# Short-convolution input projection: all three gate products of pairs 1 to 3 moved to the seven-product block scheme, block sums formed on GpSimd, bank and copy schedule rearranged

A Trainium2 kernel in raw Bass, reviewed for correctness before it was run.

## The reference

~~~python
import math
import jax, jax.numpy as jnp
from jax import lax
import numpy as np
D_MODEL = 1024
BATCH = 1
SEQ = 512
DEPTH = 2
CHUNK = 64
Q_BLOCK = 128
N_HEADS = 8
QK_NOPE_DIM = 128
QK_ROPE_DIM = 64
V_HEAD_DIM = 128
Q_LORA_RANK = 512
KV_LORA_RANK = 256
ROPE_THETA = 10000.0
MAX_POS_OFFSET = 16384
CONV_WIDTH = 3
D_FF = ((8 * D_MODEL // 3 + 255) // 256) * 256
RMS_EPS = 1e-6
N_MLA_LAYERS = (DEPTH + 1) // 2
N_CONV_LAYERS = DEPTH // 2
MLA_IN_DIM = Q_LORA_RANK + KV_LORA_RANK + QK_ROPE_DIM
kernel_name = "hybrid_mla_shortconv_swiglu_trunk"
def rms_norm(x, g):
    xf = x.astype(jnp.float32)
    y = xf * lax.rsqrt(jnp.mean(xf * xf, axis=-1, keepdims=True) + RMS_EPS)
    return (y * g.astype(jnp.float32)).astype(x.dtype)
def rope_tables(positions):
    inv_freq = 1.0 / (ROPE_THETA ** (jnp.arange(0, QK_ROPE_DIM, 2, dtype=jnp.float32) / QK_ROPE_DIM))
    ang = positions.astype(jnp.float32)[..., None] * inv_freq
    return jnp.cos(ang), jnp.sin(ang)
def apply_rope(x, cos, sin):
    xf = x.astype(jnp.float32)
    x1, x2 = jnp.split(xf, 2, axis=-1)
    out = jnp.concatenate([x1 * cos - x2 * sin, x1 * sin + x2 * cos], axis=-1)
    return out.astype(x.dtype)
def chunk_causal_mla_attention(q_n, q_r, k_n, k_r, v):
    bsz, seq, h, _ = q_n.shape
    nb = seq // Q_BLOCK
    scale = 1.0 / math.sqrt(QK_NOPE_DIM + QK_ROPE_DIM)
    qn_b = q_n.reshape(bsz, nb, Q_BLOCK, h, QK_NOPE_DIM).transpose(1, 0, 2, 3, 4)
    qr_b = q_r.reshape(bsz, nb, Q_BLOCK, h, QK_ROPE_DIM).transpose(1, 0, 2, 3, 4)
    k_chunk = jnp.arange(seq) // CHUNK
    def one_block(args):
        qn, qr, blk = args
        q_chunk = (blk * Q_BLOCK + jnp.arange(Q_BLOCK)) // CHUNK
        s = (jnp.einsum('bqhd,bkhd->bhqk', qn, k_n).astype(jnp.float32)
             + jnp.einsum('bqhd,bkd->bhqk', qr, k_r).astype(jnp.float32)) * scale
        mask = k_chunk[None, :] <= q_chunk[:, None]
        s = jnp.where(mask[None, None], s, jnp.float32(-1e30))
        p = jax.nn.softmax(s, axis=-1).astype(v.dtype)
        return jnp.einsum('bhqk,bkhd->bqhd', p, v)
    out = lax.map(one_block, (qn_b, qr_b, jnp.arange(nb)))
    return out.transpose(1, 0, 2, 3, 4).reshape(bsz, seq, h, V_HEAD_DIM)
def mla_mixer(h, positions, w_in, g_cq, g_ckv, w_uq, w_ukv, w_o):
    bsz, seq, _ = h.shape
    proj = h @ w_in
    c_q = proj[..., :Q_LORA_RANK]
    c_kv = proj[..., Q_LORA_RANK:Q_LORA_RANK + KV_LORA_RANK]
    k_r = proj[..., Q_LORA_RANK + KV_LORA_RANK:]
    c_q = rms_norm(c_q, g_cq)
    c_kv = rms_norm(c_kv, g_ckv)
    q = (c_q @ w_uq).reshape(bsz, seq, N_HEADS, QK_NOPE_DIM + QK_ROPE_DIM)
    q_n, q_r = q[..., :QK_NOPE_DIM], q[..., QK_NOPE_DIM:]
    kv = (c_kv @ w_ukv).reshape(bsz, seq, N_HEADS, QK_NOPE_DIM + V_HEAD_DIM)
    k_n, v = kv[..., :QK_NOPE_DIM], kv[..., QK_NOPE_DIM:]
    cos, sin = rope_tables(positions)
    q_r = apply_rope(q_r, cos[:, :, None, :], sin[:, :, None, :])
    k_r = apply_rope(k_r, cos, sin)
    attn = chunk_causal_mla_attention(q_n, q_r, k_n, k_r, v)
    return attn.reshape(bsz, seq, N_HEADS * V_HEAD_DIM) @ w_o
def short_conv_mixer(h, w_in, conv_w, w_out):
    bcx = h @ w_in
    b_gate = bcx[..., :D_MODEL]
    c_gate = bcx[..., D_MODEL:2 * D_MODEL]
    xp = bcx[..., 2 * D_MODEL:]
    u = c_gate * xp
    u_conv = lax.conv_general_dilated(
        u, conv_w[:, None, :].astype(u.dtype), window_strides=(1,),
        padding=[(CONV_WIDTH - 1, 0)], dimension_numbers=('NWC', 'WIO', 'NWC'),
        feature_group_count=D_MODEL)
    return (b_gate * u_conv) @ w_out
def swiglu(h, w_gate, w_up, w_down):
    return (jax.nn.silu(h @ w_gate) * (h @ w_up)) @ w_down
def setup_inputs(seed: int = 0) -> dict:
    key = jax.random.key(seed)
    ks = jax.random.split(key, 24)
    def w(k, shape, fan_in):
        return jax.random.normal(k, shape, jnp.float32) * (fan_in ** -0.5)
    def gain(k, shape):
        return 1.0 + 0.05 * jax.random.normal(k, shape, jnp.float32)
    x = jax.random.normal(ks[0], (BATCH, SEQ, D_MODEL), jnp.float32)
    offset = jax.random.randint(ks[1], (BATCH, 1), 0, MAX_POS_OFFSET, dtype=jnp.int32)
    positions = (offset + jnp.arange(SEQ, dtype=jnp.int32)[None, :]).astype(jnp.int32)
    L_a, L_b = N_MLA_LAYERS, N_CONV_LAYERS
    return {
        "x": x,
        "positions": positions,
        "mla_norm": gain(ks[2], (L_a, D_MODEL)),
        "mla_w_in": w(ks[3], (L_a, D_MODEL, MLA_IN_DIM), D_MODEL),
        "mla_g_cq": gain(ks[4], (L_a, Q_LORA_RANK)),
        "mla_g_ckv": gain(ks[5], (L_a, KV_LORA_RANK)),
        "mla_w_uq": w(ks[6], (L_a, Q_LORA_RANK, N_HEADS * (QK_NOPE_DIM + QK_ROPE_DIM)), Q_LORA_RANK),
        "mla_w_ukv": w(ks[7], (L_a, KV_LORA_RANK, N_HEADS * (QK_NOPE_DIM + V_HEAD_DIM)), KV_LORA_RANK),
        "mla_w_o": w(ks[8], (L_a, N_HEADS * V_HEAD_DIM, D_MODEL), N_HEADS * V_HEAD_DIM),
        "conv_norm": gain(ks[9], (L_b, D_MODEL)),
        "conv_w_in": w(ks[10], (L_b, D_MODEL, 3 * D_MODEL), D_MODEL),
        "conv_w": w(ks[11], (L_b, CONV_WIDTH, D_MODEL), CONV_WIDTH),
        "conv_w_out": w(ks[12], (L_b, D_MODEL, D_MODEL), D_MODEL),
        "ffn_norm": gain(ks[13], (DEPTH, D_MODEL)),
        "ffn_w_gate": w(ks[14], (DEPTH, D_MODEL, D_FF), D_MODEL),
        "ffn_w_up": w(ks[15], (DEPTH, D_MODEL, D_FF), D_MODEL),
        "ffn_w_down": w(ks[16], (DEPTH, D_FF, D_MODEL), D_FF),
        "final_norm": gain(ks[17], (D_MODEL,)),
    }
def reference(x, positions, mla_norm, mla_w_in, mla_g_cq, mla_g_ckv, mla_w_uq,
              mla_w_ukv, mla_w_o, conv_norm, conv_w_in, conv_w, conv_w_out,
              ffn_norm, ffn_w_gate, ffn_w_up, ffn_w_down, final_norm):
    h = x
    for i in range(DEPTH):
        j = i // 2
        if i % 2 == 0:
            h = h + mla_mixer(rms_norm(h, mla_norm[j]), positions, mla_w_in[j],
                              mla_g_cq[j], mla_g_ckv[j], mla_w_uq[j], mla_w_ukv[j], mla_w_o[j])
        else:
            h = h + short_conv_mixer(rms_norm(h, conv_norm[j]), conv_w_in[j],
                                     conv_w[j], conv_w_out[j])
        h = h + swiglu(rms_norm(h, ffn_norm[i]), ffn_w_gate[i], ffn_w_up[i], ffn_w_down[i])
    return rms_norm(h, final_norm)
_drawn_inputs = setup_inputs
def setup_inputs(seed=0):
    import zlib
    import numpy as np
    out = dict(_drawn_inputs(seed))
    spreads = {}
    factors = {'mla_norm': 3.256,
     'mla_g_cq': 5.611,
     'mla_g_ckv': 3.639,
     'ffn_norm': 3.196,
     'conv_norm': 4.398}
    for name, (base, spread) in spreads.items():
        noise = np.random.default_rng([zlib.crc32(name.encode()), seed]).standard_normal(out[name].shape)
        drawn = base * np.exp(spread * noise) if base else spread * noise
        out[name] = __import__('jax').numpy.asarray(drawn.astype(out[name].dtype))
    for name, factor in factors.items():
        out[name] = (out[name] * factor).astype(out[name].dtype)
    return out
~~~

## The kernel before

This version passed the check below.

Parts that the change does not touch are left out, as marked.

~~~python
from collections import Counter
from contextlib import ExitStack, contextmanager
import math
import numpy as np
import concourse.bass as bass
from concourse import mybir
F32 = mybir.dt.float32
F32R = mybir.dt.float32r
I32 = mybir.dt.int32
ALU = mybir.AluOpType
ACT = mybir.ActivationFunctionType
AX_X = mybir.AxisListType.X
ds = bass.ds
P = 128
SEQ = 512
TOK = SEQ // P
D = 1024
KD = D // P
HEADS, NOPE, ROPE, VDIM = 8, 128, 64, 128
QRANK, KVRANK = 512, 256
KQ, KKV = QRANK // P, KVRANK // P
D_FF = (8 * D // 3 + 255) // 256 * 256
KF = D_FF // P
CONV = 3
EPS = 1e-6
SCALE = 1.0 / math.sqrt(NOPE + ROPE)
HALF = ROPE // 2
SLOT = KD * 2 * P
PAIRS = HEADS // 2
UQ_N = KQ * 2 * (NOPE + ROPE)
UKV_N = KKV * 2 * (NOPE + VDIM)
LAST_K = [range(0, 8), range(8, 14), range(14, KF)]
PARTS_FIRST = [(0, 0), (0, 1), (1, 0), (1, 1), (0, 2), (2, 0), (1, 2), (2, 1), (2, 2)]
DOWN_ORDER = [PARTS_FIRST + [(3, 0), (3, 2), (3, 1)]] * 2
PART_N = [len(ks) * 2 * P for ks in LAST_K]
DOWN_SIZES = [[PART_N[i] for _, i in order] for order in DOWN_ORDER]
VEC_ROWS = [("mla_norm", KD), ("mla_g_cq", KQ), ("mla_g_ckv", KKV), ("ffn_norm0", KD), ("conv_norm", KD),
            ("ffn_norm1", KD), ("final_norm", KD), ("conv_w", CONV * KD)]
VEC = {}
for _name, _rows in VEC_ROWS:
    VEC[_name] = sum(r for _, r in VEC_ROWS[:len(VEC)])
N_VEC = sum(r for _, r in VEC_ROWS)
FREQ, SIGN, HALF_PI, HEAD_MASK = N_VEC, N_VEC + 1, N_VEC + 2, N_VEC + 3
N_COLS = N_VEC + 5
PT_STEP = 3 * P
QN, QR = 0, 2 * SEQ
KN = QR + SEQ
VV = KN + 2 * SEQ
PT = [VV + TOK * 2 * VDIM, VV + TOK * 2 * VDIM + TOK * PT_STEP + P]
MASK_K = PT[0]
MID_TILES = -(-(PT[1] + TOK * PT_STEP) // SEQ)
CKV = (HEADS - KKV) * SEQ
K_PAIRS = KD // 2
HT = SEQ // 2
BLOCK = K_PAIRS * P
X_B11, X_B12, X_B21, X_B22, X_T1, X_T2, X_T3, X_T4, X_FORMS = range(9)
X_PAIR = X_FORMS * HT
TILE_BYTES = SEQ * 4
PHASE = 256
PLACE = 32
SUMS_AT = [0, 6 * TILE_BYTES]
FORMS_AT = 12 * TILE_BYTES + PLACE
INNER_AT = FORMS_AT + 2 * K_PAIRS * X_PAIR * 4 + PHASE
INNER_HI_AT = PLACE
HELD = 5
MIXER_IN_AT = 2 * MID_TILES * TILE_BYTES + PLACE
MID_AT = [i * MID_TILES * TILE_BYTES + PLACE for i in range(2)]
TAIL_HI_AT, TAIL_LO_AT = ([FORMS_AT + n * TILE_BYTES for n in at] for at in ((10, 14, 2, 6), (12, 8, 4, 0)))
MIX_AT = INNER_AT + 2 * KD * TILE_BYTES
CONV_AT = HEAD_OUT_AT = (INNER_AT, INNER_AT + KD * TILE_BYTES)
SIN_AT, SQ_AT, *SECOND_AT, SOFTMAX_AT = (INNER_AT + (2 * KD + i) * TILE_BYTES for i in range(5))
ARENA = INNER_AT + KF * TILE_BYTES
INNER_TAIL_AT = [FORMS_AT + n * TILE_BYTES for n in (10, 18)]
DOWN_SUMS_AT = [FORMS_AT - PLACE + PHASE + n * TILE_BYTES for n in (26, 29)]
PI_BELOW = 3.1415925
ROUND = 1.5 * 2.0 ** 23
FIRST_K = ((0, 1), (1, 2), (2, 3), (3, 5), (5, KD))
FIRST_N = 3 * P
FIRST_PIECES = [(int(k0 >= 5), (k0 - 5 * (k0 >= 5)) * FIRST_N, (k1 - 5 * (k0 >= 5)) * FIRST_N) for k0, k1 in FIRST_K]
X_BY_ACT = 2
WARM_UP = 13
MASKED = -float(2.0 ** 93)
Q_BANKS, K_BANKS, V_BANKS, TURNED, HEAD_BANKS = (4, 5, 6), (1, 2), (4, 5), ((7, 0, 1, 3), (7, 0, 6, 0)), (3, 7)
LATENT_BANKS, KEY_BANK, CQ_BANKS = (4, 5), 6, (1, 2, 0, 3)
W_O_BANKS, DOWN_BANKS, CONV_OUT_BANKS = ((4, 5), (2, 6)), ((4, 5), (6, 7)), ((0, 1), (2, 3))
GATE_BANK, UP_BANK = 4, 0
LEFT_BANKS, HALF_BANKS = (4, 5, 7, 6), (7, 5)
ROUND_USES = dict(b0=5, b1=4, b2=3, b3=4, b4=2, b5=2, b6=2, b7=3)
PROB = [[h * 1280 + x for x in (0, 128, 384, 768)] for h in range(2)]
def two_pi_parts():
    rest, parts = 2 * math.pi, []
    for _ in range(2):
        exponent = math.floor(math.log2(rest))
        unit = 2.0 ** (exponent - 11)
# ... lines 95 to 97 left out
class Tally:
# ... lines 99 to 108 left out
    def loop(self, engine, rounds, **per):
# ... lines 110 to 115 left out
        self.here, self.per, self.i = Counter(), {}, None
def wait(engine, semaphore, count):
    if not (isinstance(count, int) and count == 0):
        engine.wait_ge(semaphore, count)
# ... lines 120 to 122 left out
def build(nc, x, head_in, positions, weights_in, out):
    with ExitStack() as ctx:
        def sb(name, cols, dt=F32):
            return ctx.enter_context(nc.sbuf_tensor(name, [P, cols], dt))
        def sem(name):
            return ctx.enter_context(nc.semaphore(name))
# ... lines 129 to 153 left out
        DOWN_SUMS = tuple(placed(n, at, 3 * BLOCK) for n, at in zip(("down_s_hi", "down_s_lo"), DOWN_SUMS_AT))
# ... lines 155 to 172 left out
        bank = [ctx.enter_context(nc.psum_tensor(f"bank{b}", [P, SEQ], F32)) for b in range(8)]
        A, MID, HEAD_OUT = (a_hi, a_lo), (mid_hi, mid_lo), (oo_hi, oo_lo)
        CONV_IN, INNER, X = (u_hi, u_lo), (inner_hi, inner_lo), (x_hi, x_lo)
        TAIL_FORMS = list(zip(tail_hi, tail_lo))
        LATENT = tuple(t[:, CKV:CKV + KKV * SEQ] for t in HEAD_OUT)
# ... lines 178 to 188 left out
            return slice(N_COLS + FIRST_K[i][0] * SEQ if i else 0, N_COLS + FIRST_K[i][1] * SEQ)
        def final_x(m):
            return raw[m // TOK][:, m % TOK * SEQ:(m % TOK + 1) * SEQ]
        top, bottom_ = cos[:, :], work[:, 3 * SEQ:4 * SEQ]
        def half_of(t, h):
            return t[:, h * HT:(h + 1) * HT]
        def y_half(j, half):
            return xT[:, j * D + half * SEQ:j * D + (half + 1) * SEQ]
        sums = work[:, 0:3 * BLOCK]
        rstd2 = tile(work, 3)
        mix_b, mix_y, mix_u = ([tile(mix, w + b) for b in range(2)] for w in (0, 2, 4))
        copies = [[t[:, g * HT:(g + 1) * HT] for t in (work[:, 5 * SEQ:6 * SEQ], acc, cos)] for g in range(2)]
        def gate_half(m, half):
            return work[:, (3 + m) * SEQ + half * HT:(3 + m) * SEQ + (half + 1) * HT]
        def gain(name, m):
            return vec[:, ds(m + VEC[name], 1)] if not isinstance(m, int) else vec[:, VEC[name] + m:VEC[name] + m + 1]
        SWAPPED = ((slice(0, ROPE), slice(ROPE, P)), (slice(ROPE, P), slice(0, ROPE)))
        OWN, OTHER = ([[slice(half + g * HALF, half + (g + 1) * HALF) for half in (0, ROPE)] for g in order] for order in ((0, 1), (1, 0)))
        def tap(t, m):
# ... lines 208 to 259 left out
        left_ready, right_ready = sem("left_ready"), sem("right_ready")
        out_stored = sem("out_stored")
        formed = [sem(f"formed{s}") for s in range(2)]
        sums_hi = [sem(f"sums_hi{s}") for s in range(2)]
        sums_split = [sem(f"sums_split{s}") for s in range(2)]
        product_done = {n: sem(f"product{n}_done") for n in (1, 2, 3, 5, 6)}
        product_copied = sem("product_copied")
        x_scaled, x_formed, x_hi_made, x_split = sem("x_scaled"), sem("x_formed"), sem("x_hi_made"), sem("x_split")
        inner_formed, inner_tail_high, inner_split = sem("inner_formed"), sem("inner_tail_high"), sem("inner_split")
        part_summed, u_made = sem("part_summed"), sem("u_made")
        mix_made = sem("mix_made")
        gate_scaled, result_added = sem("gate_scaled"), sem("result_added")
        inner_ready = sem("inner_ready")
        step = sem("step")
        own = sem("own")
        block = ctx.enter_context(nc.Block())
        @block.sync
        def _(sp):
            T = Tally()
            def load(s, c, n=SLOT, unused=False):
                k = T.add(f"slot{s}")
                if not unused:
                    wait(sp, w_split[s], k - 1)
                sp.dma_start(raw[s][:, 0:n].rearrange("p (o n) -> p o n", o=1),
                             weights_in[ds(c, 1), :, 0:n].rearrange("o p n -> p o n")).then_inc(raw_loaded[s], 16)
            def loads(c0, rounds, sizes):
                per = len(sizes)
                with T.loop(sp, rounds, slot0=per // 2, slot1=per // 2) as i:
# ... lines 288 to 308 left out
                load(c % 2, c, n)
            c = loads(6, PAIRS - 1, [UQ_N, UKV_N])
            c = loads(c, 2, [SLOT] * 2)
            for layer in range(2):
                c = loads(c, KF // 2, [SLOT] * 2)
                for k, n in enumerate(DOWN_SIZES[layer]):
                    load(k % 2, c + k, n)
                c += len(DOWN_SIZES[layer])
                if layer == 0:
                    c = loads(c, 8, [SLOT] * 2)
            for j in range(TOK - 1):
                sp.wait_ge(left_ready, j + 1)
                sp.wait_ge(right_ready, j + 1)
                sp.dma_start(out[j * P:(j + 1) * P, :], xT[:, j * D:(j + 1) * D]).then_inc(out_stored, 16)
            sp.wait_ge(left_ready, TOK)
            sp.dma_start(out[(TOK - 1) * P:, 0:SEQ], y_half(TOK - 1, 0)).then_inc(out_stored, 16)
            sp.wait_ge(out_stored, 16 * (TOK + 1))
        @block.gpsimd
        def _(pool):
            pool.wait_ge(piece_hi, 4)
            pool.dma_start(sin[:, :].bitcast(I32), positions.partition_broadcast(P)).then_inc(positions_loaded, 16)
            n = [0]
            def do(instruction):
                instruction.then_inc(own, 1)
                n[0] += 1
                pool.wait_ge(own, n[0])
            do(pool.memset(ident[:, :], 0.0))
            pool.affine_select(out=ident[:, :], in_=ident[:, :], compare_op=ALU.not_equal, fill=1.0, base=0,
                               pattern=[[-1, P]], channel_multiplier=1).then_inc(ident_made, 1)
            def add_query_squares(m):
                pool.wait_ge(squared, m + 1)
                if m > 1:
                    pool.wait_ge(query_squares_added, m - 1)
                pool.tensor_tensor(acc[:, :], acc[:, :], query_squares[m], ALU.add).then_inc(query_squares_added, 1)
            add_query_squares(1)
            seconds = [0]
            key, turned_key, part = tile(work, 0), tile(work, 1), tile(work, 2)
            pool.wait_ge(trig_done, 3)
            pool.wait_ge(drained[KEY_BANK], 1)
            do(pool.tensor_tensor(turned_key, key, cos[:, :], ALU.mult))
            for to, of in SWAPPED:
                do(pool.tensor_tensor(part[to, :], key[of, :], sin[of, :], ALU.mult))
            pool.tensor_tensor(turned_key, turned_key, part, ALU.add).then_inc(key_rotated, 1)
            for m in range(2, KQ):
                add_query_squares(m)
            pool.wait_ge(query_squares_added, KQ - 1)
            pool.wait_ge(query_mask, 2)
            pool.wait_ge(rotated, 1)
            for h in range(2):
                for rows in OWN[h]:
                    pool.tensor_copy(second[h][rows, :], tile(work, 5)[rows, :]).then_inc(second_ready, 1)
                    seconds[0] += 1
                    pool.wait_ge(second_ready, seconds[0])
            pool.wait_ge(key_mask, 2)
            for h in range(2):
                pool.wait_ge(key_ready, h + 1)
                rows = OTHER[h][0]
                pool.tensor_copy(tile(a_lo, KQ + KKV + h)[rows, :], mid_lo[rows, MASK_K:MASK_K + SEQ]).then_inc(key_masked, 1)
                pool.wait_ge(key_masked, h + 1)
            def split(s, n=SLOT):
                pool.wait_ge(hi_split[s], T.add(f"slot{s}") - 1)
                pool.tensor_tensor(w_lo[s][:, 0:n], raw[s][:, 0:n], w_hi[s][:, 0:n], ALU.subtract).then_inc(w_split[s], 1)
            T = Tally()
            T.add("slot0", 3)
            T.add("slot1", 3)
            split(0, UQ_N)
            T.add("rope")
            with T.loop(pool, PAIRS - 1, slot0=1, slot1=1, rope=1):
                split(1, UKV_N)
                pool.wait_ge(rope_ready, T.add("rope"))
                split(0)
            split(1)
        @block.tensor
        def _(pe):
            T = Tally()
            def open_bank(b):
                wait(pe, drained[b], T.add(f"b{b}") - 1)
            def taken(b):
                pe.wait_ge(drained[b], T.now(f"b{b}"))
            def product(o, lhs, rhs, start, stop):
                pe.matmul(o, lhs[0], rhs[0], start=start, stop=False, skip_group_check=True)
                pe.matmul(o, lhs[0], rhs[1], start=False, stop=False, skip_group_check=True)
                return pe.matmul(o, lhs[1], rhs[0], start=False, stop=stop, skip_group_check=True)
            def slot(s, c0):
                return w_hi[s][:, c0:c0 + P], w_lo[s][:, c0:c0 + P]
            def operand(buf, k):
# ... lines 395 to 397 left out
                return tile(buf[0], k), tile(buf[1], k)
            def chunk(s, banks, buf, ks=range(KD), first=True, last=True, ready=None, n0=0):
                pe.wait_ge(w_split[s], T.add(f"slot{s}"))
                if first:
                    for b in banks:
                        open_bank(b)
                k_tiles(s, banks, buf, ks, first, last, ready, n0).then_inc(chunk_done[s], 1)
            def k_tiles(s, banks, buf, ks, first, last, ready=None, n0=0):
                for n, k in enumerate(ks):
                    if ready is not None and buf is X:
                        pe.wait_ge(x_split, ready + k // 2 * 2 + 1)
                    elif ready is not None:
                        pe.wait_ge(operand_ready, ready + k + 1)
                    for m, b in enumerate(banks):
                        mm = product(bank[b][:, :], slot(s, ((n0 + n) * len(banks) + m) * P), operand(buf, k),
# ... lines 413 to 503 left out
            def scores():
# ... lines 505 to 507 left out
                for h in range(2):
                    pe.wait_ge(drained[Q_BANKS[h]], queries[h])
                    pe.wait_ge(drained[K_BANKS[h]], keys[h])
                    for qi in range(TOK):
                        L = (qi + 1) * P
# ... lines 513 to 659 left out
            def last_pair(s, b, ks, ends):
                pe.wait_ge(w_split[s], T.add(f"slot{s}"))
                if ks[0] == 0:
                    open_bank(b)
# ... lines 664 to 674 left out
                mm.then_inc(chunk_done[s], 1)
            def ffn(made, last=False):
                chunk(0, [0, 1], X, ready=T.now("x"))
                stat(4, KD)
                chunk(1, [2, 3], X)
                pe.wait_ge(x_split, T.add("x", 2 * K_PAIRS))
                with T.loop(pe, KF // 2 - 1, slot0=1, slot1=1, sums0=1, sums1=1, copied=6,
                            b0=1, b1=1, b2=1, b3=1, b4=1, b5=1, b6=1, b7=1):
# ... lines 683 to 688 left out
                last_tiles(1, plain1, LAST_K[1])
                pe.wait_ge(operand_ready, made + KF)
                pe.wait_ge(inner_split, T.add("inner_forms", K_PAIRS))
                winograd(0, 0, inner_block, DOWN_SUMS)
                chunk(1, plain0, INNER, LAST_K[0], True, False)
# ... lines 694 to 699 left out
                    last_pair(1, plain1[0], LAST_K[1], True)
                else:
                    chunk(1, plain1, INNER, LAST_K[0], True, False)
                    chunk(0, plain1, INNER, LAST_K[2], False, False)
                    last_tiles(1, plain1, LAST_K[1])
                return made + KF
            made = ffn(made)
            for pair in range(K_PAIRS):
                s = pair % 2
                chunk(s, [2, 3], A, ready=None if pair else made)
                if pair:
                    winograd(1 - s, UP_BANK, conv_block, in_turn=True)
                else:
                    stat(6, KD)
                    chunk(1, [0, 1], A)
                    pe.wait_ge(x_split, T.add("x", K_PAIRS))
                winograd(s, GATE_BANK, conv_block)
            made += KD
            for s, ks in ((0, range(6)), (1, range(2))):
                pe.wait_ge(w_split[s], T.add(f"slot{s}"))
                for b in CONV_OUT_BANKS[s]:
                    open_bank(b)
                k_tiles(s, CONV_OUT_BANKS[s], CONV_IN, ks, True, False, ready=made)
            k_tiles(0, CONV_OUT_BANKS[0], CONV_IN, range(6, KD), False, True, ready=made, n0=6).then_inc(chunk_done[0], 1)
            k_tiles(1, CONV_OUT_BANKS[1], CONV_IN, range(2, KD), False, True, n0=2).then_inc(chunk_done[1], 1)
            for s in range(2):
                chunk(s, CONV_OUT_BANKS[s], CONV_IN)
# ... lines 727 to 735 left out
            def turn_right(h):
                for j in range(2 * h, 2 * h + 2):
                    open_bank(j)
                for m in range(KD // 2, KD):
                    pe.wait_ge(weighted, m + 1 + (h if m == KD - 1 else 0))
                    for j in range(2 * h, 2 * h + 2):
                        c = (m - KD // 2) * P
# ... lines 743 to 763 left out
        def _(act):
            T = Tally()
# ... lines 766 to 932 left out
            def conv_scaled(k):
                if k > 1:
                    act.wait_ge(x_split, T.now("x") + k - 1)
                for h in range(2):
                    act.activation(tile(conv_form[k % 2], h), tile(xT, 2 * k + h), ACT.Copy, scale=gain("conv_norm", 2 * k + h)).then_inc(x_scaled, 1)
                T.add("scaled", 2)
            def conv_tail_hi(k):
                act.wait_ge(x_formed, T.add("formed_x"))
                act.activation(tail_hi[k][:, :], conv_form[k % 2][:, 2 * SEQ:X_PAIR], ACT.Copy).then_inc(x_hi_made, 1)
            def mixer_out(banks, norm):
                for pair in range(KD // 2):
                    x_operands(pair, banks[pair % 2], norm, lambda: split(pair % 2))
            def x_operands(k, banks, norm, split_next):
                buf, half = x_form[k % 2], X_PAIR // 2
                def part_hi(n):
                    cols = slice(k * X_PAIR + n * half, k * X_PAIR + (n + 1) * half)
                    act.activation(x_hi[:, cols], buf[:, n * half:(n + 1) * half], ACT.Copy).then_inc(x_hi_made, 1)
                if k < K_PAIRS - 1:
                    split_next()
                if k > 1:
                    act.wait_ge(x_split, T.now("x") + 2 * (k - 1))
                for h, b in enumerate(banks):
                    act.wait_ge(drained[b], T.add(f"b{b}"))
                    act.activation(tile(buf, h), tile(xT, 2 * k + h), ACT.Copy, scale=gain(norm, 2 * k + h)).then_inc(x_scaled, 1)
                act.wait_ge(x_scaled, T.add("scaled", 2))
                part_hi(0)
# ... lines 959 to 965 left out
                    T.add("x", 2 * K_PAIRS)
            def silu(m):
                act.wait_ge(gate_scaled, T.add("gated"))
                act.activation(tile(work, 3 + m), tile(work, 3 + m), ACT.Silu).then_inc(silu_done, 1)
            def blocks_hi(s):
                k = T.add(f"slot{s}")
                act.wait_ge(formed[s], T.add(f"formed{s}"))
                act.wait_ge(chunk_done[s], k - 1)
                act.activation(block_hi[s][:, :], raw[s][:, :], ACT.Copy).then_inc(hi_split[s], 1)
            def sums_hi_of(s, dst=None):
                act.activation((dst or s_hi[s])[:, :], sums, ACT.Copy).then_inc(sums_hi[s], 1)
            def copy(g, n):
                b = (GATE_BANK, UP_BANK)[g] + (n == 5)
                act.wait_ge(product_done[n], T.add(f"p{n}"))
                act.activation(copies[g][(1, 5, 6).index(n)], bank[b][:, 0:HT], ACT.Copy).then_inc(product_copied, 1)
            def copy_last(g, s):
                b = (GATE_BANK, UP_BANK)[g]
                act.wait_ge(drained[b + 2], T.add(f"b{b + 2}"))
                act.wait_ge(chunk_done[s], T.now(f"slot{s}"))
                act.activation(copies[g][0], bank[b][:, 0:HT], ACT.Copy).then_inc(drained[b], 1)
                T.add(f"b{b}")
            def inner_his(ms, ready):
                for m in ms:
                    if m > 1:
                        act.wait_ge(inner_ready, ready + m - 1)
                    take(tile(inner_hi, m), tile(inner, m))
            def gate(copy_first=False):
# ... lines 993 to 1016 left out
            def down_copy(n):
                act.wait_ge(product_done[n], T.add(f"p{n}"))
                act.activation(down_copies[n], bank[int(n == 5)][:, 0:HT], ACT.Copy).then_inc(product_copied, 1)
            def pair_squares(pair):
                for h in range(2):
                    act.wait_ge(result_added, T.add("result"))
# ... lines 1023 to 1079 left out
            def ffn(layer):
# ... lines 1081 to 1084 left out
                sums_hi_of(0)
                act.wait_ge(drained[1], T.add("b1"))
                for m in range(2):
                    act.activation(tile(work, 3 + m), tile(work, 3 + m), ACT.Silu).then_inc(silu_done, 1)
# ... lines 1089 to 1119 left out
            banks_used(dict(b6=1))
            def taps(m):
                for b in range(2):
                    act.wait_ge(u_made, m + b + 1)
                    act.activation(mix_y[b], mix_u[b], ACT.Copy, scale=tap(CONV - 1, m + b)).then_inc(taps_started, 1)
            def mixed_hi(m):
                for b in range(2):
                    act.wait_ge(mix_made, m + b + 1)
                    take(tile(u_hi, m + b), mix_b[b])
            blocks_hi(0)
            sums_hi_of(0)
            split(1)
            copy(0, 1)
            copy(0, 5)
            copy(0, 6)
            copy_last(0, 0)
            banks_used(dict(b0=1, b1=1, b2=1, b3=1, b5=1, b7=1))
            for pair in range(1, K_PAIRS):
                s = pair % 2
                blocks_hi(1 - s)
                sums_hi_of(1 - s)
                taps(2 * pair - 2)
                mixed_hi(2 * pair - 2)
                banks_used(dict(b2=1, b3=1))
                copy(1, 1)
                copy(1, 5)
                blocks_hi(s)
                sums_hi_of(s)
                copy(1, 6)
                copy_last(1, 1 - s)
                split(1 - s)
                copy(0, 1)
                copy(0, 5)
                copy(0, 6)
                copy_last(0, s)
                banks_used(dict(b1=1, b3=1, b5=1, b7=1))
            split(1)
            taps(KD - 2)
            mixed_hi(KD - 2)
            mixer_out(CONV_OUT_BANKS, "ffn_norm1")
            ffn(1)
            T.add("b7")
            def half_square(h):
                act.wait_ge(result_added, T.add("result"))
                if h == 0:
# ... lines 1165 to 1170 left out
            def right(j):
                act.wait_ge(token_scaled, j // 2 + 1)
                act.wait_ge(right_turned, j + 1)
                act.activation(y_half(j, 1), bank[j][:, :], ACT.Copy, scale=query_scale[:, j:j + 1]).then_inc(right_ready, 1)
            half_square(0)
            half_rms(0)
# ... lines 1177 to 1185 left out
        def _(v):
            T = Tally()
            def do(instruction):
                instruction.then_inc(step, 1)
                T.add("step")
            def settle():
                v.wait_ge(step, T.now("step"))
            def drain(b, instruction):
                instruction.then_inc(drained[b], 1)
                T.add(f"b{b}")
            def ready(instruction):
                instruction.then_inc(operand_ready, 1)
                T.add("operand")
            def all_ready():
                v.wait_ge(operand_ready, T.now("operand"))
            def landed(*banks):
                for b in banks:
                    v.wait_ge(drained[b], T.now(f"b{b}"))
            def done(s, before=0):
                v.wait_ge(chunk_done[s], T.now(f"slot{s}") - before)
            def split(s, n=SLOT):
# ... lines 1207 to 1451 left out
            def x_forms(k):
# ... lines 1453 to 1459 left out
                settle()
                v.tensor_tensor(t4, b21, t2, ALU.subtract).then_inc(x_formed, 1)
            def conv_forms(k):
                b11, b12, b21, b22, t1, t2, t3, t4 = (conv_form[k % 2][:, n * HT:(n + 1) * HT] for n in range(X_FORMS))
# ... lines 1464 to 1468 left out
                settle()
                v.tensor_tensor(t4, b21, t2, ALU.subtract).then_inc(x_formed, 1)
            def conv_tail_rest(k):
                v.wait_ge(x_hi_made, T.add("x"))
                v.tensor_tensor(tail_lo[k][:, :], conv_form[k % 2][:, 2 * SEQ:X_PAIR], tail_hi[k][:, :], ALU.subtract).then_inc(x_split, 1)
            def x_rest_of(k, n):
                half = X_PAIR // 2
                cols, own = slice(k * X_PAIR + n * half, k * X_PAIR + (n + 1) * half), slice(n * half, (n + 1) * half)
                v.wait_ge(x_hi_made, T.add("x"))
                v.tensor_tensor(x_lo[:, cols], x_form[k % 2][:, own], x_hi[:, cols], ALU.subtract).then_inc(x_split, 1)
            def mixer_out(all_banks, scale=None):
                for c in range(K_PAIRS):
# ... lines 1481 to 1496 left out
                    x_rest_of(c, 1)
            def forms(s):
                blocks = [raw[s][:, k * BLOCK:(k + 1) * BLOCK] for k in range(4)]
                s1, s2, s4 = (sums[:, k * BLOCK:(k + 1) * BLOCK] for k in range(3))
                a21, a11, a12, a22 = blocks
                v.wait_ge(raw_loaded[s], T.now(f"slot{s}") * 16)
                wait(v, sums_split[1 - s], T.now(f"sums{1 - s}"))
                do(v.tensor_tensor(s1, a21, a22, ALU.add))
                settle()
                do(v.tensor_tensor(s2, s1, a11, ALU.subtract))
                do(v.tensor_tensor(a21, a11, a21, ALU.subtract))
                settle()
                v.tensor_tensor(s4, a12, s2, ALU.subtract).then_inc(formed[s], 1)
            def forms_split(s, sums_of=None):
                v.wait_ge(hi_split[s], T.add(f"slot{s}") - 1)
                v.tensor_tensor(block_lo[s][:, :], raw[s][:, :], block_hi[s][:, :], ALU.subtract).then_inc(w_split[s], 1)
                hi, rest = sums_of or (s_hi[s], s_lo[s])
                v.wait_ge(sums_hi[s], T.add(f"sums{s}"))
                v.tensor_tensor(rest[:, :], sums, hi[:, :], ALU.subtract).then_inc(sums_split[s], 1)
            def plain_round():
                forms(0)
                done(0)
                inverse_rms(4)
                scaled(3, 0)
                scaled(4, 1)
                forms_split(0)
                forms(1)
                done(1)
# ... lines 1525 to 1528 left out
            def gate_times_rms(m, banks):
                landed(*banks)
                t = tile(work, 3 + m)
                v.tensor_tensor(t, t, rstd[:, :], ALU.mult).then_inc(gate_scaled, 1)
            def top_left(g, dst):
                v.wait_ge(product_copied, T.add("copied"))
                v.wait_ge(product_done[2], T.add("p2"))
                b = (GATE_BANK, UP_BANK)[g] + 2
                drain(b, v.tensor_tensor(dst(0, 0), bank[b][:, 0:HT], copies[g][0], ALU.add))
            def top_right(g, dst):
                v.wait_ge(product_copied, T.add("copied", 2))
                v.wait_ge(product_done[3], T.add("p3"))
                b = (GATE_BANK, UP_BANK)[g] + 1
                drain(b, v.tensor_tensor(dst(0, 1), bank[b][:, 0:HT], copies[g][2], ALU.add))
            def bottom(g, dst):
                done(g)
                b = (GATE_BANK, UP_BANK)[g]
# ... lines 1546 to 1554 left out
            def winograd_round(f, last=False):
                def up_half(m, half):
                    return inner[:, ds(f * SEQ + (m * SEQ + half * HT), HT)]
                forms_split(1)
# ... lines 1559 to 1644 left out
            def ffn(name):
# ... lines 1646 to 1688 left out
                def last_pair():
# ... lines 1690 to 1693 left out
                    v.wait_ge(w_split[0], T.now("slot0"))
                    v.wait_ge(sums_split[0], T.now("sums0"))
                    weigh(range(KD // 2))
                    split(1, PART_N[1])
# ... lines 1698 to 1701 left out
                    settle()
                    v.wait_ge(tile_summed, T.add("summed"))
                    add_scaled(DOWN_BANKS[1][0], KD - 2)
                    added()
                    weigh([KD - 2])
                    add_squares([tile(work, 4)])
                def next_forms():
                    v.wait_ge(sums_split[0], T.now("sums0"))
                    forms(0)
                split(1, PART_N[1])
# ... lines 1712 to 1732 left out
                if name:
                    conv_operands()
                else:
                    last_pair()
            clear_acc()
            mixer_out(W_O_BANKS)
            ffn("conv_norm")
            def u_half(m, half):
                return mix_u[m][:, half * HT:(half + 1) * HT]
            def corners(s):
                done(s)
                b = GATE_BANK
                v.wait_ge(drained[b], T.add(f"b{b}"))
                drain(b + 3, v.tensor_tensor(u_half(1, 0), bank[b + 3][:, 0:HT], copies[0][0], ALU.add))
                v.tensor_tensor(u_half(1, 1), copies[0][0], copies[0][1], ALU.add).then_inc(part_summed, 1)
                v.wait_ge(part_summed, T.add("parts"))
                for b in range(2):
                    v.tensor_tensor(mix_u[b], mix_u[b], mix_y[b], ALU.mult).then_inc(u_made, 1)
            def conv_mix(m):
                v.wait_ge(u_made, m + 2)
                for b in range(2):
                    v.wait_ge(taps_started, m + b + 1)
                    do(v.scalar_tensor_tensor(mix_y[b][:, 1:], mix_u[b][:, 0:SEQ - 1], tap(CONV - 2, m + b), mix_y[b][:, 1:], ALU.mult, ALU.add))
                settle()
                for b in range(2):
                    do(v.scalar_tensor_tensor(mix_y[b][:, 2:], mix_u[b][:, 0:SEQ - 2], tap(CONV - 3, m + b), mix_y[b][:, 2:], ALU.mult, ALU.add))
                settle()
                for b in range(2):
                    v.tensor_tensor(mix_b[b], mix_b[b], mix_y[b], ALU.mult).then_inc(mix_made, 1)
                v.wait_ge(mix_made, m + 2)
            def drained_part(tiles, b0, scale):
                for b in range(2):
                    drain(b0 + b, v.tensor_tensor(tiles[b], bank[b0 + b][:, :], scale, ALU.mult))
                landed(b0, b0 + 1)
            def b_half(m, half):
                return mix_b[m][:, half * HT:(half + 1) * HT]
            def corners_b(s):
                done(s)
                b = UP_BANK
                v.wait_ge(drained[b], T.add(f"b{b}"))
                do(v.tensor_tensor(b_half(1, 1), copies[1][0], copies[1][1], ALU.add))
                drain(b + 3, v.tensor_tensor(b_half(1, 0), bank[b + 3][:, 0:HT], copies[1][0], ALU.add))
                settle()
                landed(b + 1, b + 2, b + 3)
            def next_forms(s):
                for n in range(2):
                    wait(v, sums_split[n], T.now(f"sums{n}"))
                forms(s)
            forms(0)
            conv_tail_rest(3)
            done(0)
            forms_split(0)
            v.wait_ge(drained[6], T.add("b6"))
            do(v.reciprocal(rstd[:, :], rstd[:, :]))
            settle()
            do(v.tensor_tensor(rstd2, rstd[:, :], rstd[:, :], ALU.mult))
            settle()
            drained_part(mix_y, 2, rstd2)
            done(1)
            for b in range(2):
                drain(b, v.tensor_copy(mix_b[b], bank[b][:, :]))
            landed(0, 1)
            split(1)
            next_forms(0)
            top_left(0, u_half)
            top_right(0, u_half)
            for pair in range(1, K_PAIRS):
                s = pair % 2
                corners(1 - s)
                forms_split(1 - s)
                conv_mix(2 * pair - 2)
                done(s)
                drained_part(mix_y, 2, rstd2)
                mixed_rests(2 * pair - 2)
                next_forms(s)
                top_left(1, b_half)
                forms_split(s)
                top_right(1, b_half)
                corners_b(1 - s)
                split(1 - s)
                if pair < K_PAIRS - 1:
                    next_forms(s)
                top_left(0, u_half)
                top_right(0, u_half)
            corners(1)
            split(1)
            conv_mix(KD - 2)
            mixed_rests(KD - 2)
            clear_acc()
            mixer_out(CONV_OUT_BANKS, rstd[:, :])
            ffn(None)
            def half_result(h):
                t, x_last = (half_of(tile(buf, m), h) for buf, m in ((work, 1), (xT, KD - 1)))
                if h == 0:
# ... lines 1827 to 1855 left out
def columns(w, cols):
    return w.reshape(-1, P, w.shape[1])[:, :, cols].transpose(1, 0, 2).reshape(P, -1)
def block_order(chunk):
    a = chunk.reshape(P, K_PAIRS, 2, 2, P)
    return np.concatenate([a[:, :, k, m].reshape(P, -1) for k, m in ((0, 1), (0, 0), (1, 0), (1, 1))], axis=1)
# ... lines 1861 to 1894 left out
def kernel(**inputs):
# ... lines 1896 to 1905 left out
    constants = np.stack([np.tile(freq, P // HALF), np.repeat([1, -1], P // 2), np.full(P, math.pi / 2),
                          np.tile(np.repeat([1, 0], HALF), 2), np.tile(np.repeat([0, 1], HALF), 2)])
# ... lines 1908 to 1916 left out
    args = {n: nc.dram_tensor(n, a.shape, mybir.dt.from_np(a.dtype), kind="ExternalInput").ap() for n, a in arrays.items()}
    out = nc.dram_tensor("out", (SEQ, D), F32, kind="ExternalOutput").ap()
# ... lines 1919 to 1922 left out
~~~

## The change

The change computes the third projection of each later column pair in the short-convolution layer by the block products already used for the other two, so TensorE does less matmul work. In the later pairs slot 0 always uses banks 4 to 7 and slot 1 banks 0 to 3, so consecutive chunks alternate between bank groups. GpSimd forms the block sums for those chunks, with a second sums buffer for slot 1, which relieves VectorE. The output projection moves to banks 4 to 7, which are free first.

~~~diff
--- before.py
+++ after.py
@@ -81,9 +81,9 @@
 WARM_UP = 13
 MASKED = -float(2.0 ** 93)
 Q_BANKS, K_BANKS, V_BANKS, TURNED, HEAD_BANKS = (4, 5, 6), (1, 2), (4, 5), ((7, 0, 1, 3), (7, 0, 6, 0)), (3, 7)
 LATENT_BANKS, KEY_BANK, CQ_BANKS = (4, 5), 6, (1, 2, 0, 3)
-W_O_BANKS, DOWN_BANKS, CONV_OUT_BANKS = ((4, 5), (2, 6)), ((4, 5), (6, 7)), ((0, 1), (2, 3))
+W_O_BANKS, DOWN_BANKS, CONV_OUT_BANKS = ((4, 5), (2, 6)), ((4, 5), (6, 7)), ((4, 5), (6, 7))
 GATE_BANK, UP_BANK = 4, 0
 LEFT_BANKS, HALF_BANKS = (4, 5, 7, 6), (7, 5)
 ROUND_USES = dict(b0=5, b1=4, b2=3, b3=4, b4=2, b5=2, b6=2, b7=3)
 PROB = [[h * 1280 + x for x in (0, 128, 384, 768)] for h in range(2)]
@@ -194,8 +194,9 @@
             return t[:, h * HT:(h + 1) * HT]
         def y_half(j, half):
             return xT[:, j * D + half * SEQ:j * D + (half + 1) * SEQ]
         sums = work[:, 0:3 * BLOCK]
+        conv_sums_of = [sums, placed("conv_sums", CONV_AT[1] + 5 * TILE_BYTES, 3 * BLOCK, F32)]
         rstd2 = tile(work, 3)
         mix_b, mix_y, mix_u = ([tile(mix, w + b) for b in range(2)] for w in (0, 2, 4))
         copies = [[t[:, g * HT:(g + 1) * HT] for t in (work[:, 5 * SEQ:6 * SEQ], acc, cos)] for g in range(2)]
         def gate_half(m, half):
@@ -265,14 +266,15 @@
         product_done = {n: sem(f"product{n}_done") for n in (1, 2, 3, 5, 6)}
         product_copied = sem("product_copied")
         x_scaled, x_formed, x_hi_made, x_split = sem("x_scaled"), sem("x_formed"), sem("x_hi_made"), sem("x_split")
         inner_formed, inner_tail_high, inner_split = sem("inner_formed"), sem("inner_tail_high"), sem("inner_split")
-        part_summed, u_made = sem("part_summed"), sem("u_made")
+        u_made = sem("u_made")
         mix_made = sem("mix_made")
         gate_scaled, result_added = sem("gate_scaled"), sem("result_added")
         inner_ready = sem("inner_ready")
         step = sem("step")
         own = sem("own")
+        conv_slots, conv_sums = [], [0, 0]
         block = ctx.enter_context(nc.Block())
         @block.sync
         def _(sp):
             T = Tally()
@@ -314,8 +316,10 @@
                 for k, n in enumerate(DOWN_SIZES[layer]):
                     load(k % 2, c + k, n)
                 c += len(DOWN_SIZES[layer])
                 if layer == 0:
+                    conv_slots.extend(T.now(f"slot{s}") for s in range(2))
+                    conv_sums[0], conv_sums[1] = KF // 2 - 1 + K_PAIRS, KF // 2 - 1
                     c = loads(c, 8, [SLOT] * 2)
             for j in range(TOK - 1):
                 sp.wait_ge(left_ready, j + 1)
                 sp.wait_ge(right_ready, j + 1)
@@ -377,8 +381,22 @@
                 split(1, UKV_N)
                 pool.wait_ge(rope_ready, T.add("rope"))
                 split(0)
             split(1)
+            def block_sums(s, loads, summed):
+                a21, a11, a12, a22 = (raw[s][:, k * BLOCK:(k + 1) * BLOCK] for k in range(4))
+                s1, s2, s4 = (conv_sums_of[s][:, k * BLOCK:(k + 1) * BLOCK] for k in range(3))
+                pool.wait_ge(raw_loaded[s], loads * 16)
+                pool.wait_ge(sums_split[s], summed)
+                do(pool.tensor_tensor(s1, a21, a22, ALU.add))
+                do(pool.tensor_tensor(s2, s1, a11, ALU.subtract))
+                do(pool.tensor_tensor(a21, a11, a21, ALU.subtract))
+                pool.tensor_tensor(s4, a12, s2, ALU.subtract).then_inc(formed[s], 1)
+            T.add("conv0", conv_slots[0] + 1)
+            T.add("conv1", conv_slots[1])
+            for pair in range(1, K_PAIRS):
+                for s in (pair % 2, 1 - pair % 2, pair % 2):
+                    block_sums(s, T.add(f"conv{s}"), conv_sums[s] + T.add(f"blocks{s}") - 1)
         @block.tensor
         def _(pe):
             T = Tally()
             def open_bank(b):
@@ -705,16 +723,18 @@
                 return made + KF
             made = ffn(made)
             for pair in range(K_PAIRS):
                 s = pair % 2
-                chunk(s, [2, 3], A, ready=None if pair else made)
                 if pair:
-                    winograd(1 - s, UP_BANK, conv_block, in_turn=True)
+                    winograd(s, (GATE_BANK, UP_BANK)[s], conv_block)
+                    winograd(1 - s, (GATE_BANK, UP_BANK)[1 - s], conv_block)
+                    winograd(s, (GATE_BANK, UP_BANK)[s], conv_block)
                 else:
+                    chunk(0, [2, 3], A, ready=made)
                     stat(6, KD)
                     chunk(1, [0, 1], A)
                     pe.wait_ge(x_split, T.add("x", K_PAIRS))
-                winograd(s, GATE_BANK, conv_block)
+                    winograd(0, GATE_BANK, conv_block)
             made += KD
             for s, ks in ((0, range(6)), (1, range(2))):
                 pe.wait_ge(w_split[s], T.add(f"slot{s}"))
                 for b in CONV_OUT_BANKS[s]:
@@ -971,10 +991,10 @@
                 k = T.add(f"slot{s}")
                 act.wait_ge(formed[s], T.add(f"formed{s}"))
                 act.wait_ge(chunk_done[s], k - 1)
                 act.activation(block_hi[s][:, :], raw[s][:, :], ACT.Copy).then_inc(hi_split[s], 1)
-            def sums_hi_of(s, dst=None):
-                act.activation((dst or s_hi[s])[:, :], sums, ACT.Copy).then_inc(sums_hi[s], 1)
+            def sums_hi_of(s, dst=None, src=sums):
+                act.activation((dst or s_hi[s])[:, :], src[:, :], ACT.Copy).then_inc(sums_hi[s], 1)
             def copy(g, n):
                 b = (GATE_BANK, UP_BANK)[g] + (n == 5)
                 act.wait_ge(product_done[n], T.add(f"p{n}"))
                 act.activation(copies[g][(1, 5, 6).index(n)], bank[b][:, 0:HT], ACT.Copy).then_inc(product_copied, 1)
@@ -1125,35 +1145,38 @@
             def mixed_hi(m):
                 for b in range(2):
                     act.wait_ge(mix_made, m + b + 1)
                     take(tile(u_hi, m + b), mix_b[b])
+            def conv_blocks_hi(s, copy_of):
+                blocks_hi(s)
+                copy(copy_of, 1)
+                sums_hi_of(s, src=conv_sums_of[s])
+                copy(copy_of, 5)
+            def last_copies(g):
+                copy(g, 6)
+                copy_last(g, g)
+                b = (GATE_BANK, UP_BANK)[g]
+                banks_used({f"b{b + 1}": 1, f"b{b + 3}": 1})
             blocks_hi(0)
             sums_hi_of(0)
-            split(1)
-            copy(0, 1)
-            copy(0, 5)
-            copy(0, 6)
-            copy_last(0, 0)
-            banks_used(dict(b0=1, b1=1, b2=1, b3=1, b5=1, b7=1))
+            banks_used(dict(b0=1, b1=1, b2=1, b3=1))
+            conv_blocks_hi(1, 0)
+            last_copies(0)
             for pair in range(1, K_PAIRS):
                 s = pair % 2
-                blocks_hi(1 - s)
-                sums_hi_of(1 - s)
+                conv_blocks_hi(1 - s, s)
                 taps(2 * pair - 2)
+                last_copies(s)
+                conv_blocks_hi(s, 1 - s)
                 mixed_hi(2 * pair - 2)
-                banks_used(dict(b2=1, b3=1))
-                copy(1, 1)
-                copy(1, 5)
-                blocks_hi(s)
-                sums_hi_of(s)
-                copy(1, 6)
-                copy_last(1, 1 - s)
-                split(1 - s)
-                copy(0, 1)
-                copy(0, 5)
-                copy(0, 6)
-                copy_last(0, s)
-                banks_used(dict(b1=1, b3=1, b5=1, b7=1))
+                last_copies(1 - s)
+                if pair < K_PAIRS - 1:
+                    conv_blocks_hi(1 - s, s)
+                else:
+                    copy(s, 1)
+                    copy(s, 5)
+                    split(1 - s)
+                last_copies(s)
             split(1)
             taps(KD - 2)
             mixed_hi(KD - 2)
             mixer_out(CONV_OUT_BANKS, "ffn_norm1")
@@ -1506,14 +1529,14 @@
                 do(v.tensor_tensor(s2, s1, a11, ALU.subtract))
                 do(v.tensor_tensor(a21, a11, a21, ALU.subtract))
                 settle()
                 v.tensor_tensor(s4, a12, s2, ALU.subtract).then_inc(formed[s], 1)
-            def forms_split(s, sums_of=None):
+            def forms_split(s, sums_of=None, src=sums):
                 v.wait_ge(hi_split[s], T.add(f"slot{s}") - 1)
                 v.tensor_tensor(block_lo[s][:, :], raw[s][:, :], block_hi[s][:, :], ALU.subtract).then_inc(w_split[s], 1)
                 hi, rest = sums_of or (s_hi[s], s_lo[s])
                 v.wait_ge(sums_hi[s], T.add(f"sums{s}"))
-                v.tensor_tensor(rest[:, :], sums, hi[:, :], ALU.subtract).then_inc(sums_split[s], 1)
+                v.tensor_tensor(rest[:, :], src[:, :], hi[:, :], ALU.subtract).then_inc(sums_split[s], 1)
             def plain_round():
                 forms(0)
                 done(0)
                 inverse_rms(4)
@@ -1738,15 +1761,14 @@
             mixer_out(W_O_BANKS)
             ffn("conv_norm")
             def u_half(m, half):
                 return mix_u[m][:, half * HT:(half + 1) * HT]
-            def corners(s):
-                done(s)
-                b = GATE_BANK
-                v.wait_ge(drained[b], T.add(f"b{b}"))
-                drain(b + 3, v.tensor_tensor(u_half(1, 0), bank[b + 3][:, 0:HT], copies[0][0], ALU.add))
-                v.tensor_tensor(u_half(1, 1), copies[0][0], copies[0][1], ALU.add).then_inc(part_summed, 1)
-                v.wait_ge(part_summed, T.add("parts"))
+            def corners(g, dst):
+                bottom(g, dst)
+                settle()
+                b = (GATE_BANK, UP_BANK)[g]
+                landed(b + 1, b + 2, b + 3)
+            def u_products():
                 for b in range(2):
                     v.tensor_tensor(mix_u[b], mix_u[b], mix_y[b], ALU.mult).then_inc(u_made, 1)
             def conv_mix(m):
                 v.wait_ge(u_made, m + 2)
@@ -1765,20 +1787,12 @@
                     drain(b0 + b, v.tensor_tensor(tiles[b], bank[b0 + b][:, :], scale, ALU.mult))
                 landed(b0, b0 + 1)
             def b_half(m, half):
                 return mix_b[m][:, half * HT:(half + 1) * HT]
-            def corners_b(s):
-                done(s)
-                b = UP_BANK
-                v.wait_ge(drained[b], T.add(f"b{b}"))
-                do(v.tensor_tensor(b_half(1, 1), copies[1][0], copies[1][1], ALU.add))
-                drain(b + 3, v.tensor_tensor(b_half(1, 0), bank[b + 3][:, 0:HT], copies[1][0], ALU.add))
-                settle()
-                landed(b + 1, b + 2, b + 3)
-            def next_forms(s):
-                for n in range(2):
-                    wait(v, sums_split[n], T.now(f"sums{n}"))
-                forms(s)
+            def c_half(m, half):
+                return mix_y[m][:, half * HT:(half + 1) * HT]
+            def conv_split(s):
+                forms_split(s, src=conv_sums_of[s])
             forms(0)
             conv_tail_rest(3)
             done(0)
             forms_split(0)
@@ -1791,31 +1805,38 @@
             done(1)
             for b in range(2):
                 drain(b, v.tensor_copy(mix_b[b], bank[b][:, :]))
             landed(0, 1)
-            split(1)
-            next_forms(0)
+            conv_split(1)
             top_left(0, u_half)
             top_right(0, u_half)
             for pair in range(1, K_PAIRS):
                 s = pair % 2
-                corners(1 - s)
-                forms_split(1 - s)
+                corners(1 - s, u_half)
+                u_products()
+                conv_split(1 - s)
                 conv_mix(2 * pair - 2)
-                done(s)
-                drained_part(mix_y, 2, rstd2)
+                top_left(s, c_half)
+                top_right(s, c_half)
+                corners(s, c_half)
+                for b in range(2):
+                    do(v.tensor_tensor(mix_y[b], mix_y[b], rstd2, ALU.mult))
+                conv_split(s)
+                if pair == K_PAIRS - 1:
+                    v.wait_ge(sums_split[s], T.now(f"sums{s}"))
                 mixed_rests(2 * pair - 2)
-                next_forms(s)
-                top_left(1, b_half)
-                forms_split(s)
-                top_right(1, b_half)
-                corners_b(1 - s)
-                split(1 - s)
+                top_left(1 - s, b_half)
+                top_right(1 - s, b_half)
+                corners(1 - s, b_half)
                 if pair < K_PAIRS - 1:
-                    next_forms(s)
-                top_left(0, u_half)
-                top_right(0, u_half)
-            corners(1)
+                    conv_split(1 - s)
+                else:
+                    split(1 - s)
+                top_left(s, u_half)
+                top_right(s, u_half)
+            settle()
+            corners(1, u_half)
+            u_products()
             split(1)
             conv_mix(KD - 2)
             mixed_rests(KD - 2)
             clear_acc()
~~~

## The check

The check is the build for the chip, then a run in the instruction-level simulator with its race detector on. The run must end, and the outputs must be finite and agree with the reference within bounds. The ways it can end:

A. it passes
B. a data race: two accesses to the same memory (SBUF, PSUM or DRAM) that nothing orders, a PSUM bank conflict among them
C. a semaphore race: a wait that different increments can meet, or an increment or clear that is not ordered with a wait and can change what the wait sees
D. deadlock or hang: instructions wait on each other for ever, whether the build finds the cycle, the simulator stops, or the run times out
E. NaN or inf turns up in an output or on the way
F. wrong values: finite, but they differ from the reference by more than the check allows
G. a read of memory that was never written or still holds another tile's data, or an access out of bounds
H. the build refuses the kernel: no space, an operand or instruction that the hardware rules do not allow, or a check of the builder such as low-precision accumulation
I. the chip stops the program with an error

## The review, before the run

**Load counts.** The conv chunks run through slots 0,1,0 / 1,0,1 / 0,1,0 / 1,0,1.
- `forms` waits for `T.now(f"slot{s}") * 16` before the tally advances, so the load with tally k needs `(k-1)*16`.
- Chunk 3 has tally N1+2. GpSimd starts `conv1` at N1 and waits for (N1+1)*16.
- Chunk 4 has tally N0+3, and `conv0` gives (N0+2)*16. Both are right.

**Sums counts.**
- Slot 1 has 10 earlier splits, `KF // 2 - 1`.
- Slot 0 has 10, plus apparently three down-projection rounds and pair 0's round, which gives 14 = `KF // 2 - 1 + K_PAIRS`.
- The three down rounds are inferred from `DOWN_ORDER`, because some of that code is hidden.
- Each overwrite of a sums buffer then waits for the previous split. That split followed ScalarE's read through `sums_hi`.

**`conv_sums` buffer.** It covers tiles 5 to 7 of `u_lo`, formerly inner tiles 13 to 15.
- The first write follows the load of chunk 3, which follows the split of chunk 1. If the hidden plain split waits for the slot's previous chunk, as `blocks_hi` does, the down matmuls are finished.
- `mixed_rests(4)` overwrites tile 5 only after the wait on `sums_split[s]` in the last pair.

**`formed`.** VectorE and GpSimd both increment it. The chain `hi_split`, `w_split`, DMA, `raw_loaded` orders the hand-over. In-place `a21` is protected by `own` waits and by `formed`.

**Banks.**
- Each block round drains b once by `copy_last`, b+1 by `top_right`, b+2 by `top_left` and b+3 by `bottom`. `last_copies` adds the same four to ScalarE's tally.
- Pair 0 adds b0 to b3 separately.
- Banks 4 to 7 finish with pair 3's b part, so the new `CONV_OUT_BANKS` fits.

**Copies.** Each round copies products 1, 5, 6, which matches `T.add("copied")` followed by `T.add("copied", 2)`. Reuse of `copies[g]` follows `settle`, `conv_split(g)` and the next PE round.

**Deadlock.** `conv_split` waits for `sums_hi`, which follows `copy(copy_of, 1)`. The PE round behind that copy was split one step earlier. Taps, `mixed_hi` and `last_copies` appear in an order that VectorE can follow. No cycle was found.

**mix buffers.** `c_half` writes `mix_y` after `conv_mix` waits for `mix_made`. The multiplication by `rstd2` is settled by the next `corners`. `mix_b` is rewritten after `mixed_rests`.

**Weight layout: the least trusted place.** Before, the first chunk of every pair (chunks 0, 3, 6, 9) went through `chunk(s, [2, 3], A, ...)`.
- That path reads `slot(s, ((n0 + n) * len(banks) + m) * P)`, so tile (k, m) sits at position 2k+m, the order `columns` produces.
- Since the old version passed, those chunks were packed plain.

Now chunks 3, 6 and 9 go through `winograd`, and `block_sums` cuts `raw[s]` into four 512-column blocks as a21, a11, a12, a22.
- `block_order` supplies that arrangement: four tiles of one (k parity, m) per block.
- In a plain chunk the first block instead holds k = 0 and 1 with both m. The second holds k = 2 and 3, and so on.

No hunk touches host packing, and `load` copies columns straight through. Nothing on the chip permutes them. The block products therefore combine the wrong weight tiles for the c gate in channels 256 to 1023. The values stay finite, but u, the convolution and the residual are grossly wrong there, and no semaphore notices.

**Smaller doubts.** Removal of `part_summed` would break a hidden user, though none is visible. `corners` relies on `bottom` using `do` for its (1,1) quarter.

Chances: A 0.15, B 0.06, C 0.02, D 0.05, E 0.01, F 0.67, G 0.01, H 0.02, I 0.01.

Forecast: F

## The result

The version gave wrong values.

~~~text
output 0 (1, 512, 1024): relative error 1.141e+00 (under 2e-2 is asked for); farthest at (0, 13, 404): 1.8234755992889404 for -4.8047895431518555
~~~

## Why

The values go wrong in how the weights are packed. Before the change, every pair of the convolution layer took its first chunk through `chunk(s, [2, 3], A, ready=None if pair else made)`. That path reads tile (k, m) at `slot(s, ((n0 + n) * len(banks) + m) * P)`. With two banks this is tile position 2k+m, the order `columns` produces.

Four pairs of three chunks put these first chunks at 0, 3, 6 and 9 of the layer. The old version passed, so those chunks were stored in plain order. The visible split keeps columns where they are: `w_lo[s][:, 0:n]` is `raw[s][:, 0:n]` minus `w_hi[s][:, 0:n]`.

After the change only pair 0 keeps the plain read, `chunk(0, [2, 3], A, ready=made)`. Pairs 1 to 3 begin with `winograd(s, (GATE_BANK, UP_BANK)[s], conv_block)`. For that path `block_sums` cuts the slot into four 512-column blocks, `a21, a11, a12, a22`. The layout this needs is the one from `block_order`: one (k parity, m) per block, with the four K pairs inside it.

The diff has no hunk at or after `columns`, `block_order` or `kernel`, so the host packing is the same in both versions. `load` and the block formation do not permute columns, so chunks 3, 6 and 9 arrive plain.

The damage can be counted.
- Tile position p holds k = p // 2, m = p % 2.
- The block path takes position 4j + i as K tile 2i + parity, with (parity, m) equal to (0,1), (0,0), (1,0), (1,1) for j = 0 to 3.
- Position 0 should be (k 0, m 1) and holds (k 0, m 0). Position 1 should be (k 2, m 1) and holds (k 0, m 1).
- Going through all sixteen, only positions 10 and 15 agree. Fourteen of the sixteen 128×128 tiles are misplaced.

The seven-product scheme then computes a product with a permuted weight matrix. The first projection is wrong for channels 256 to 1023. It multiplies into `mix_u`, passes through the taps and the gate, and `conv_w_out` spreads it over all output channels. The residual, the second feed-forward layer and the final norm follow. Everything stays finite, and 1.141 fits an output most of whose last layer is unrelated to the reference. The farthest element, (0, 13, 404), locates nothing, because the output projection has mixed the channels by then.

No repair is shown. The smallest one is to pass the first projection's column pairs 1, 2 and 3 (chunks 3, 6 and 9) through `block_order` when the host packs them, and to leave chunks 0 and 1 plain. This is not run. It would cure the cause, since the device code already expects that order. Going back to the plain read for those chunks would also match the data, but it gives up the change.

The move of `CONV_OUT_BANKS`, the choice of GpSimd to form the sums, the `conv_sums` buffer and the removal of `part_summed` do not cause this mismatch. The result names no race and no hang. It does not prove that each of those edits yields right values, because the wrong weights would hide a second fault. The body of `winograd` and the effect of dropping `in_turn=True` are not visible either.

## On a chip

Yes. The wrong tiles are multiplied whatever executes the program, so a chip would return wrong outputs too, and this fault by itself raises no error. This rests on the code: the packing order and the block order disagree before any timing matters.

## The review in hindsight

The review named both the cause and the letter. The deciding step was to ask what the data looked like, not only who orders its accesses: "Since the old version passed, those chunks were packed plain." It joined that to "No hunk touches host packing, and `load` copies columns straight through." The two together leave only one possible layout in the slot.

It stopped at "combine the wrong weight tiles" without counting them. Setting position 2k+m against the order in `block_order` shows that two of sixteen tiles agree. That puts a number to the review's "grossly wrong" and would have supported less weight on A.

The counts for loads, sums and banks were worked out, those for slot 0's sums partly by inference from hidden code. The run reported neither a race nor a hang, which is consistent with them but does not prove each one.

## What to carry to other kernels

When a matrix product moves from one device path to another, write down the tile order each path reads and compare it with what the host packs for exactly those chunks. If the old path passed and the packing is unchanged, the old path's order is what memory holds. Careful semaphores and banks do not protect against this, because every access is ordered and the numbers are simply other numbers.
